# A change to a kernel

A Trainium2 kernel in raw Bass. Each change is traced through the code before it is run; then its result is given, and at the end why.

## The inputs

From the reference program:

~~~python
D_MODEL = 2048
BATCH = 1
SEQ = 256
DEPTH = 1
D_MIX = D_MODEL
DA_WIDTH = D_MIX // 2
DA_HEADS = 8
DA_V_DIM = DA_WIDTH // DA_HEADS
DA_HEAD_DIM = DA_V_DIM // 2
HG_WIDTH = D_MIX - DA_WIDTH
HG_HEADS = 8
HG_V_DIM = HG_WIDTH // HG_HEADS
HG_K_DIM = 128
HG_KEY_WIDTH = HG_HEADS * HG_K_DIM
HG_CHUNK = 64
SPLIT_SIZES = (DA_WIDTH, DA_WIDTH, DA_WIDTH, HG_KEY_WIDTH, HG_KEY_WIDTH, HG_WIDTH, HG_WIDTH)
D_IN = sum(SPLIT_SIZES)
Q_BLOCK = 128
NUM_BUCKETS = 32
MAX_DISTANCE = 128
N_MEM = 256
MEM_HEADS = 4
MEM_HEAD_DIM = D_MODEL // MEM_HEADS
D_FF = 5632
CONV_WIDTH = 3
EPS = 1e-6
CHUNK = 64
HEAD_DIM = 128
D_MIX_2 = D_MODEL
W_A = 6 * HEAD_DIM
W_B = 6 * HEAD_DIM
N_POOL_GROUPS = 4
POOL_WINDOWS = (2, 4, 8, 16)
G_C = HEAD_DIM
W_C = N_POOL_GROUPS * G_C
D_IN_TOT = 3 * W_A + 2 * W_B + W_C
K_SHORT = 3
K_CONFORMER = 31
K_FFN = 3
RMS_EPS = 1e-6
LN_EPS = 1e-5
_drawn_inputs = setup_inputs
def setup_inputs(seed=0):
    out = dict(first_inputs(seed))
    for name, value in second_inputs(seed + 1).items():
        if name != "x":
            out[name + "_2"] = value
    return out
def setup_inputs(seed=0):
    import zlib
    import numpy as np
    out = dict(_drawn_inputs(seed))
    spreads = {}
    factors = {'lam_q1': 8.0,
     'norm_mem_w': 4.077,
     'mem_kv_norm_w': 2.868,
     'conv_b': 3.121,
     'conv_b_bias_2': 6.047,
     'ln_b_bias_2': 8.0,
     'conv_ffn_bias_2': 7.009}
    for name, (base, spread) in spreads.items():
        noise = np.random.default_rng([zlib.crc32(name.encode()), seed]).standard_normal(out[name].shape)
        drawn = base * np.exp(spread * noise) if base else spread * noise
        out[name] = __import__('jax').numpy.asarray(drawn.astype(out[name].dtype))
    for name, factor in factors.items():
        out[name] = (out[name] * factor).astype(out[name].dtype)
    return out
~~~

## The kernel

This version passes the check below. Parts that the changes do not touch are left out, as marked.

~~~python
import concourse.bass as bass
from concourse import mybir
from collections import namedtuple
from contextlib import ExitStack, contextmanager
F32 = mybir.dt.float32
F32R = mybir.dt.float32r
U32 = mybir.dt.uint32
ALU = mybir.AluOpType
ACT = mybir.ActivationFunctionType
AX = mybir.AxisListType.X
P = 128
TOK = 256
DM = 2048
KT = DM // P
FF = 5632
FT = FF // P
# ... lines 17 to 21 left out
CONF_TAPS = 31
WB = 768
SLOTS = 4
# ... lines 25 to 32 left out
BIAS_SCALE = 8.0
LAM_INIT = 0.2
WINDOWS = (2, 4, 8, 16)
NREL = 384
UPAD = 2
PPAD = 16
GPAD = CONF_TAPS - 1
# ... lines 40 to 56 left out
    for n, kind in enumerate(PARTS.get((name, b), "")):
# ... lines 58 to 77 left out
        g.before = found[GEMMS[len(found) - 1][0]] if found else None
# ... lines 79 to 85 left out
STATS = [("hg_fm", 0), ("mem_k", 1), ("mem_q", 0), ("up", 1), ("conf", 0), ("up_2", 1)]
STD_END = [2, 4, 5, 6, 8, 9]
def sum_banks(gemms):
    return [3 + 4 * ((gemms[name].first_block + (n not in (3, 5))) % 2) for n, (name, _) in enumerate(STATS)]
GROUPS = [
    ("in", 8, False), ("mem", 8, False), ("mix_h", 4, True), ("mix_a", 4, True), ("mem_q", 8, False),
    ("mem_o", 8, False), ("up", 8, False), ("down", FT, True), ("in_2", 8, False),
    ("pool", 2, False), ("gated", 3, True), ("conf", 3, False), ("up_2", 8, False), ("down_2", FT, True),
]
def group_plan():
    ready, src, r, s = {}, {}, 0, 0
    for name, n, by_dve in GROUPS:
        ready[name], src[name] = r, s
        r += n
# ... lines 100 to 109 stand in the diff
    ("norm_mix_pre_2", KT), ("norm_mix_post_2", KT), ("norm_ffn_pre_2", KT), ("norm_ffn_post_2", KT),
    ("conv_w", 3 * 2 * FT), ("conv_b", 2 * FT), ("conv_ffn_w_2", 3 * 2 * FT), ("conv_ffn_bias_2", 2 * FT),
    ("conv_a_w_2", 18), ("conv_b_w_2", 6 * CONF_TAPS), ("conv_b_bias_2", 6), ("ln_b_gain_2", 6),
    ("ln_b_bias_2", 6), ("pool_scale_2", 4), ("hg_lb_raw", 16), ("da_subln_w", 1), ("hg_norm_w", 1),
]
PCOL = {}
# ... lines 116 to 119 left out
CONSTS = [
    ("ident", P), ("ones", P), ("inv_count", 4 * PPAD), ("eps", 2),
# ... lines 122 to 133 left out
LEVELS, CARRY, NHG = 0, 7 * P, 7 * P + TOK
class Steps:
    def __init__(self, eng, sem, count=0):
        self.eng, self.sem, self.n, self.off = eng, sem, count, 0
    def inc(self, ins):
        ins.then_inc(self.sem, 1)
        self.n += 1
        return self.n + self.off
    def wait(self, value=None):
        self.eng.wait_ge(self.sem, self.n + self.off if value is None else value)
# ... lines 144 to 151 left out
def build(nc, A):
# ... lines 153 to 156 left out
    with ctx:
        at = [16512]
# ... lines 159 to 166 left out
        def sem(name):
            return ctx.enter_context(nc.semaphore(name))
# ... lines 169 to 190 left out
        KB = 1024
# ... lines 192 to 239 left out
        gated = [(of[:, :, 0], of[:, :, 1]) for of in (gu, gu_2)]
# ... lines 241 to 245 left out
        glu = inside("glu", [P, 6, GPAD + TOK], 32 * KB + Y_AT)
        acc = inside("acc", [P, 6, TOK], 39 * KB)
# ... lines 248 to 251 left out
        px = inside("px", [P, 4, PPAD + TOK], 60 * KB)
# ... lines 253 to 255 left out
        lnz = inside("lnz", [P, 6, TOK], 77 * KB)
# ... lines 257 to 262 left out
        def pc(name, i=0, n=1):
            return par[:, PCOL[name] + i:PCOL[name] + i + n]
        def cc(name, i=0, n=P):
            return con[:, CCOL[name] + i:CCOL[name] + i + n]
# ... lines 267 to 279 left out
        w_pair_made, first_taps, rows_stored, row_loaded = (sem(n) for n in ("w_pair_made", "first_taps", "rows_stored", "row_loaded"))
# ... lines 281 to 289 left out
        dve_steps, act_steps = sem("dve_steps"), sem("act_steps")
# ... lines 291 to 295 left out
        ones_made, square_high, square_split = sem("ones_made"), sem("square_high"), sem("square_split")
        gate_act, forget_made, log_made, cum_made = (sem(n) for n in ("gate_act", "forget_made", "log_made", "cum_made"))
        cum_exp, kdec_exp, kdec_made = sem("cum_exp"), sem("kdec_exp"), sem("kdec_made")
        kdec_turned, kdec_t_done, diff_made, diff_exp = (sem(n) for n in ("kdec_turned", "kdec_t_done", "diff_made", "diff_exp"))
        level_in, level_mm, level_kept = sem("level_in"), sem("level_mm"), sem("level_kept")
        outer_done, state_made, rec_done, rec_copied = (sem(n) for n in ("outer_done", "state_made", "rec_done", "rec_copied"))
# ... lines 302 to 308 stand in the diff
        stored, kk_ready, x_reloaded = sem("stored"), sem("kk_ready"), sem("x_reloaded")
        block = ctx.enter_context(nc.Block())
        LAST_STORES = (3, 0, 2), (5, 2, 2), (7, 4, 2), (8, 6, 1), (9, 7, 1)
        def view_of(u, s):
            n = SLOTS * u + s if isinstance(u, int) else None
            return TOKENS if any(g.token_major and n is not None and g.first_chunk <= n < g.end_chunk for g in GM.values()) else FEATURES
        def end_bank(t, q):
            return y_bank(GM["down_2"], 2 * t + q // 2, q % 2)
        def attention_steps(slots):
            return {k: t for t, k in enumerate(slots)}
# ... lines 319 to 323 left out
        def own_pieces(g, b, k):
            early = lambda p: p.kind == "F" and p.chunks < g.chunks
            return [i for i, p in enumerate(pieces_of(g.name, b)) if p.chunks + SLOTS - early(p) == k and p.chunks < g.chunks]
        def late_pieces(g, b, k, slots):
            if (g.name, b) in PARTS:
                return [i for i, p in enumerate(pieces_of(g.name, b)) if k == SLOTS and p.chunks == g.chunks]
            return [k - SLOTS] if slots is None else slots.get(k, ())
        def run_product(eng, g, split, piece, first=None, extra=None, also=None, slots=None, loops=()):
# ... lines 332 to 405 left out
        def tail(g, piece, at=None):
# ... lines 407 to 421 left out
        def at_slot(slot, fn):
            def go(k):
                if k == slot:
                    fn()
            return go
# ... lines 427 to 442 left out
        def _(sp):
            first_source = 16 * SOURCES["hg_fm"]
            def x_pair(j):
                sp.dma_start(x[:, 2 * j:2 * j + 2], A["x"][:, 2 * j:2 * j + 2]).then_inc(x_loaded[j], 16)
            def first_block(c):
                if c >= SLOTS:
                    sp.wait_ge(chunk_split, c - (SLOTS - 1))
                sp.dma_start(raw[:, c % SLOTS], A["weights"][first_source + c]).then_inc(raw_loaded[c % SLOTS], 16)
            x_pair(0)
            sp.dma_start(raw[:, 0, 0:BANK], A["weights"][first_source, :, 0:BANK]).then_inc(first_loaded, 16)
            sp.dma_start(raw[:, 0, BANK:CW], A["weights"][first_source, :, BANK:CW]).then_inc(raw_loaded[0], 16)
# ... lines 454 to 457 left out
            def whole_chunks(first, end, source=None):
                shift = 0 if source is None else source - first
                with sp.Fori(first // SLOTS, end // SLOTS) as i:
                    for s in range(SLOTS):
                        sp.wait_ge(chunk_split, SLOTS * i + s - (SLOTS - 1))
                        sp.dma_start(raw[:, s], A["weights"][SLOTS * i + (s + shift)]).then_inc(raw_loaded[s], 16)
# ... lines 464 to 507 left out
            for added, pair, pairs in LAST_STORES:
                own = slice(2 * pair, 2 * (pair + pairs))
                sp.wait_ge(end_added, added)
                sp.dma_start(A["out"][:, own], x[:, own]).then_inc(stored, 16)
            sp.wait_ge(stored, 16 * len(LAST_STORES))
        @block.gpsimd
        def _(pool):
            late = slice(PCOL["conv_w"], PCOL["conv_a_w_2"])
            pool.wait_ge(x_loaded[2], 16)
            for early in (slice(PCOL["norm_mix_w"] + KT, late.start), slice(late.stop, NPAR)):
                pool.dma_start(par[:, early], A["params"][:, early]).then_inc(params_loaded, 16)
            pool.dma_start(con[:, :], A["consts"]).then_inc(consts_loaded, 16)
            pool.dma_start(lam_in[:, :, :], A["lam"].partition_broadcast(P)).then_inc(consts_loaded, 16)
# ... lines 521 to 549 left out
            def sums_of_squares(turn, squares):
# ... lines 551 to 556 left out
                TT(sumsq[:, 0], sumsq[:, 0], sumsq[:, 1], ALU.add).then_inc(sums_ready, 1)
# ... lines 558 to 561 left out
            pool.dma_start(relb[0:33, :], A["rel_bias"]).then_inc(table_loaded, 16)
            pool.dma_start(onehot[:, :], A["onehot"]).then_inc(table_loaded, 16)
            pool.dma_start(flip[:, :], A["flip"]).then_inc(table_loaded, 16)
            pool.dma_start(par[:, late], A["params"][:, late]).then_inc(late_params, 16)
            pool.wait_ge(std_ready, STD_END[0])
            pool.dma_start(hg_con[:, :], A["hg_consts"]).then_inc(hg_con_loaded, 16)
# ... lines 568 to 575 left out
            pool.dma_start(mem_x[:, :, :], A["mem"]).then_inc(mem_loaded, 16)
            sums(mem_x, once(mem_loaded))
            pool.wait_ge(operand_ready, READY["mem"] + 8)
            pool.dma_start(x[:, :, :], A["x"]).then_inc(x_reloaded, 16)
# ... lines 580 to 586 left out
            pool.dma_start(pw[:, :, :], A["pool_w"]).then_inc(pool_w_loaded, 16)
# ... lines 588 to 595 left out
        def _(act):
            steps = Steps(act, act_steps)
            def split(u, s):
# ... lines 599 to 601 left out
                nc.scalar.activation(w_hi[view_of(u, s)][:, s], raw[:, s], ACT.Copy).then_inc(hi_rounded, 1)
            def read_out(ins):
                ins.then_inc(act_evac, 1)
# ... lines 605 to 608 left out
            def take_token_major(g, dst, slot):
                def piece(b, i, parity):
# ... lines 611 to 613 left out
                    read_out(nc.scalar.activation(dst(b, i), ps[:, 4 * parity + i], ACT.Copy,
                                                  scale=small[:, 56 + 2 * slot + i // 2:57 + 2 * slot + i // 2]))
                return piece
            def root(n, by_token=False):
                act.wait_ge(sum_done, n + 1)
                slot = STATS[n][1]
                nc.scalar.activation(rstd[:, slot], ps[:, SUM_BANK[n], 0:TOK], ACT.Sqrt, scale=1.0 / DM, bias=cc("eps", 0, 1)).then_inc(std_ready, 1)
                if by_token:
                    nc.scalar.activation(small[:, 56 + 2 * slot:58 + 2 * slot], ps[:, SUM_BANK[n], TOK:TOK + 2], ACT.Sqrt,
                                         scale=1.0 / DM, bias=cc("eps", 0, 1)).then_inc(std_ready, 1)
            def round_pair(j, src, col, ready):
                ready(j)
                for e in range(2):
                    ins = nc.scalar.activation(op_hi[:, 2 * j + e], src[:, 2 * j + e], ACT.Copy, scale=col(2 * j + e))
                ins.then_inc(operand_hi, 1)
# ... lines 629 to 645 left out
            act.dma_start(par[:, norm0], A["params"][:, norm0]).then_inc(norm_loaded, 16)
# ... lines 647 to 652 left out
            nc.scalar.activation(op_hi[:, 0], x[:, 0], ACT.Copy, scale=pc("norm_mix_w", 0)).then_inc(first_tile_hi, 1)
            act.wait_ge(first_loaded, 16)
            nc.scalar.activation(w_hi[FEATURES][:, 0, 0:BANK], raw[:, 0, 0:BANK], ACT.Copy).then_inc(first_rounded, 1)
            nc.scalar.activation(op_hi[:, 1], x[:, 1], ACT.Copy, scale=pc("norm_mix_w", 1)).then_inc(operand_hi, 1)
            act.wait_ge(raw_loaded[0], 16)
            nc.scalar.activation(w_hi[FEATURES][:, 0, BANK:CW], raw[:, 0, BANK:CW], ACT.Copy).then_inc(hi_rounded, 1)
# ... lines 659 to 672 left out
            def bias_out():
                for j in range(4):
                    act.wait_ge(bias_flipped, j + 1)
                    nc.scalar.activation(bias[:, 2 * j:2 * j + 2], results(0, j), ACT.Copy).then_inc(bias_made, 1)
            def rows_out():
                act.wait_ge(rows_turned, 1)
                nc.scalar.activation(post_rows[0:3 * KT, :], ps[0:3 * KT, 5, 0:P], ACT.Copy).then_inc(rows_copied, 1)
            def in_root():
                act.wait_ge(consts_loaded, 32)
                nc.scalar.activation(ones_r[:, :], ones, ACT.Copy).then_inc(ones_made, 1)
# ... lines 683 to 698 left out
            def level_exps(level):
# ... lines 700 to 702 left out
                nc.scalar.activation(v[:, :, 0], v[:, :, 0], ACT.Exp, scale=-1.0).then_inc(diff_exp, 1)
# ... lines 704 to 714 left out
            def kdec_out():
                for j in range(4):
                    act.wait_ge(kdec_turned, j + 1)
                    nc.scalar.activation(r_f[:, 2 * j:2 * j + 2], ps[:, KDEC_BANKS + j].rearrange("p (a t) -> p a t", a=2), ACT.Copy).then_inc(kdec_t_done, 1)
# ... lines 719 to 730 left out
            def square_hi(n, squared, pairs):
                for j in pairs:
                    act.wait_ge(head_sq, 4 * n + j + 1)
                    nc.scalar.activation(sq_high[n][:, 2 * j:2 * j + 2], squared[:, 2 * j:2 * j + 2], ACT.Copy).then_inc(square_high, 1)
            def head_roots(scaled, n, bank0):
                for j in range(4):
                    act.wait_ge(head_mean, 4 * n + j + 1)
                    steps.inc(nc.scalar.activation(scaled[:, 2 * j:2 * j + 2], ps[:, bank0 + j].rearrange("p (a t) -> p a t", a=2), ACT.Ln,
                                                   scale=1.0 / P, bias=cc("eps", 0, 1)))
                for j in range(4):
                    steps.wait()
                    nc.scalar.activation(scaled[:, 2 * j:2 * j + 2], scaled[:, 2 * j:2 * j + 2], ACT.Exp, scale=-0.5).then_inc(head_rstd, 1)
            def head_hi(j, out, at0, stage):
                act.wait_ge(operand_src, SRC[stage] + j + 1)
                nc.scalar.activation(op_hi[:, at0 + 2 * j:at0 + 2 * j + 2], out[:, 2 * j:2 * j + 2], ACT.Copy).then_inc(operand_hi, 1)
            def rec_out(j):
# ... lines 747 to 749 left out
                nc.scalar.activation(r_e[:, 2 * j:2 * j + 2], ps[:, REC_BANKS + j].rearrange("p (a t) -> p a t", a=2), ACT.Copy).then_inc(rec_copied, 1)
# ... lines 751 to 760 left out
            def probs(item):
# ... lines 762 to 764 left out
                for m in range(2):
                    nc.scalar.activation(logit[:, item % 2, m, 0:nk], logit[:, item % 2, m, 0:nk], ACT.Exp,
                                         scale=1.0 / BIAS_SCALE, bias=small[:, 8 + 4 * (item % 2) + m:9 + 4 * (item % 2) + m],
                                         accum_out=small[:, 16 + 4 * (item % 2) + m:17 + 4 * (item % 2) + m]).then_inc(probs_done, 1)
            def turn_out(item, bank0):
# ... lines 770 to 774 left out
                nc.scalar.activation(attn_t[:, item % 2, 0:nk], ps[:, bank0 + 2, 0:nk], ACT.Copy).then_inc(attn_t_done, 1)
            def head_out(h, bank0):
                act.wait_ge(av_done, 2 * h + 2)
                nc.scalar.activation(da_o[:, h], ps[:, bank0 + 3, 0:TOK], ACT.Copy).then_inc(da_copied, 1)
# ... lines 779 to 812 left out
            def memory_attention(turn, t):
                bank0 = memory_banks(turn)
                if 2 <= t < 6:
# ... lines 816 to 820 left out
                    nc.scalar.activation(mp_t[:, h % 2, :, qb * P:(qb + 1) * P],
                                         ps[:, bank0 + 1, 0:TOK].rearrange("p (k t) -> p k t", k=2), ACT.Copy).then_inc(mp_t_done, 1)
# ... lines 823 to 828 left out
                if t in (4, 6):
                    for j in range(2):
                        q = 2 * (2 * turn + (t - 4) // 2) + j
                        act.wait_ge(mpv_done, q + 1)
                        nc.scalar.activation(op_hi[:, 2 * q:2 * q + 2], ps[:, bank0 + 2 + j].rearrange("p (a t) -> p a t", a=2), ACT.Copy).then_inc(operand_hi, 1)
# ... lines 834 to 838 left out
            def feed_forward(g, gd, turn, n, w, bname):
# ... lines 840 to 842 left out
                def taps(b, kind):
# ... lines 844 to 849 left out
                    for t in range(4):
                        ins = nc.scalar.activation(buf[:, t], up[:, t, UPAD:UPAD + TOK], ACT.Identity,
                                                   scale=par[:, bass.ds(PCOL[w] + 4 * FT + kind * FT + t + 4 * b, 1)],
                                                   bias=par[:, bass.ds(PCOL[bname] + kind * FT + t + 4 * b, 1)])
                    ins.then_inc(tap_made, 1)
# ... lines 855 to 857 left out
                def high(b):
                    act.wait_ge(operand_src, s0 + 4 * b + 4)
                    nc.scalar.activation(high_of[:, bass.ds(4 * b, 4)], cv[:, :], ACT.Copy).then_inc(operand_hi, 4)
# ... lines 861 to 875 left out
            def two_roots():
                root(4)
                act.wait_ge(second_square, 1)
                nc.scalar.activation(rstd[:, 1], rstd[:, 1], ACT.Sqrt, scale=1.0 / DM, bias=cc("eps", 0, 1)).then_inc(std_ready, 1)
            def conf_gate(b):
                act.wait_ge(dve_evac, GM["conf"].first_evac + 2 * b + 2)
# ... lines 882 to 886 left out
                    conf_gate(b - 1)
                if (b, k - 2) in CONF_AT:
                    first_tap(b - 1)
            def first_tap(pair):
                act.wait_ge(conf_used, pair + 1)
                for i in (2 * pair, 2 * pair + 1):
# ... lines 893 to 898 stand in the diff
            def pool_out():
                act.wait_ge(pool_mixed, 1)
                for i in range(4):
                    steps.inc(nc.scalar.activation(pa[:, i, PPAD:PPAD + TOK], ps[:, 3 + 4 * (i // 2), (i % 2) * TOK:(i % 2 + 1) * TOK], ACT.Copy,
                                                   scale=pc("pool_scale_2", i)))
                for j in range(2):
                    steps.wait(steps.n - 2 + 2 * j)
                    nc.scalar.activation(y_hi[:, 2 * j:2 * j + 2], pa[:, 2 * j:2 * j + 2, PPAD:PPAD + TOK], ACT.Copy).then_inc(operand_hi, 1)
            def beside_gated(b, k):
                if (b, k) == (1, 5):
                    pool_out()
                if (b, k) == (1, 8):
# ... lines 911 to 916 stand in the diff
                    act.wait_ge(ln_centred, j + 1)
                    nc.scalar.activation(lnz[:, 2 * j:2 * j + 2], acc[:, 2 * j:2 * j + 2], ACT.Square).then_inc(ln_sq, 1)
            def load_table(kind):
                steps.wait()
                steps.inc(nc.scalar.activation(small[:, 62:63], cc("eps", 0, 1), kind))
            def ln_root():
                act.wait_ge(ln_var, 1)
                nc.scalar.activation(hbuf[:, 0, 1], ps[:, LN_BANK, LN_VAR], ACT.Sqrt, scale=1.0 / WB, bias=cc("eps", 1, 1)).then_inc(ln_std, 1)
            def ln_silu():
                for j in range(3):
                    act.wait_ge(ln_scaled, j + 1)
                    for i in (2 * j, 2 * j + 1):
                        steps.inc(nc.scalar.activation(lnz[:, i], acc[:, i], ACT.Silu, scale=pc("ln_b_gain_2", i), bias=pc("ln_b_bias_2", i)))
                    steps.wait()
                    nc.scalar.activation(y_hi[:, 4 + 2 * j:6 + 2 * j], lnz[:, 2 * j:2 * j + 2], ACT.Copy).then_inc(operand_hi, 1)
# ... lines 932 to 939 left out
            def y_root(turn, t):
                act.wait_ge(y_partial, turn + 1)
                act.wait_ge(y_squared, 8 * turn + 7 + t)
                nc.scalar.activation(tok_rstd[:, t:t + 1], tok_sums[:, t, 3:4], ACT.Sqrt, scale=1.0 / DM, bias=tok_bias[:, t:t + 1]).then_inc(y_rooted, 1)
            def y_scale(g, turn, t, pair, end):
                act.wait_ge(y_inverted, 2 * turn + t + 1)
                act.wait_ge(dve_evac, g.first_evac + 2 * ((end - 1) // 2) + t + 1)
                y = y_tok[turn][:, t, pair * TOK:end * TOK]
                nc.scalar.activation(y, y, ACT.Copy, scale=tok_rstd[:, t:t + 1]).then_inc(y_scaled[t], end - pair)
# ... lines 949 to 954 left out
                return go
            def whole(g, hooks, end):
                for n in range(SLOTS, end):
                    split(*divmod(g.first_chunk + n, SLOTS))
                    for hook in hooks:
                        hook(n)
# ... lines 961 to 967 stand in the diff
            y_root(0, 0)
            y_scale(out_2, 0, 0, 0, 6)
            y_scale(out_2, 0, 0, 6, 8)
            y_square(out_2, 0, 3, 1)
            y_root(0, 1)
            def half_pair(t):
# ... lines 974 to 978 left out
                for e in range(2):
                    ins = nc.scalar.activation(op_hi[:, e, ts], x[:, e, ts], ACT.Copy, scale=pc("norm_ffn_pre_2", e))
                ins.then_inc(half_rounded if t == 0 else operand_hi, 1)
            y_scale(out_2, 0, 1, 0, 1)
            half_pair(0)
            y_scale(out_2, 0, 1, 1, 2)
            half_pair(1)
            late_split(0)
            y_scale(out_2, 0, 1, 2, 4)
            up_2_pair(1)
            y_scale(out_2, 0, 1, 4, 6)
            late_split(1)
            up_2_pair(2)
            y_scale(out_2, 0, 1, 6, 8)
# ... lines 993 to 997 left out
            whole(down_2, (last_pieces(GM["up_2"], gate), squares_beside(down_2, 1, half_end(down_2, DOWN_2_CHUNKS)),
                           at_slot(total - 2, lambda: load_table(ACT.Sqrt))), total)
# ... lines 1000 to 1008 left out
        def _(dve):
            steps = Steps(dve, dve_steps)
            upd = Steps(dve, x_updated)
            STT = nc.vector.scalar_tensor_tensor
            TT = nc.vector.tensor_tensor
            TS = nc.vector.tensor_scalar
            def split(u, s):
                dve.wait_ge(hi_rounded, SLOTS * u + (s + 1))
                view = view_of(u, s)
                TT(w_lo[view][:, s], raw[:, s], w_hi[view][:, s].bitcast(F32), ALU.subtract).then_inc(chunk_split, 1)
# ... lines 1019 to 1059 left out
            def rest_of(hi, lo, src, q):
                dve.wait_ge(operand_hi, q + 1)
                TT(lo, src, hi.bitcast(F32), ALU.subtract).then_inc(operand_ready, 1)
            def low_pair(stage, src, col):
                def go(j):
                    dve.wait_ge(operand_hi, READY[stage] + j + 1)
                    for e in range(2):
                        t = 2 * j + e
                        ins = STT(op_lo[:, t], src[:, t], col(t), op_hi[:, t].bitcast(F32), ALU.mult, ALU.subtract)
                    ins.then_inc(operand_ready, 1)
# ... lines 1070 to 1084 left out
            TT(w_lo[FEATURES][:, 0, 0:BANK], raw[:, 0, 0:BANK], w_hi[FEATURES][:, 0, 0:BANK].bitcast(F32), ALU.subtract).then_inc(first_split, 1)
# ... lines 1086 to 1088 left out
            TT(w_lo[FEATURES][:, 0, BANK:CW], raw[:, 0, BANK:CW], w_hi[FEATURES][:, 0, BANK:CW].bitcast(F32), ALU.subtract).then_inc(chunk_split, 1)
# ... lines 1090 to 1097 left out
            def scalars():
                dve.wait_ge(consts_loaded, 32)
                dve.wait_ge(params_loaded, 32)
                for i in range(2):
                    nc.vector.tensor_tensor_reduce(out=r_j[:, i, 0:64], in0=lam_in[:, 2 * i], in1=lam_in[:, 2 * i + 1], scale=1.0, scalar=0.0,
                                                   op0=ALU.mult, op1=ALU.add, accum_out=small[:, i:i + 1]).then_inc(lam_summed, 1)
                steps.inc(TT(small[:, 48:56], raw0, raw1, ALU.max))
                steps.wait()
                TT(small[:, 32:40], raw0, small[:, 48:56], ALU.subtract).then_inc(lb_shifted, 1)
                TT(small[:, 40:48], raw1, small[:, 48:56], ALU.subtract).then_inc(lb_shifted, 1)
# ... lines 1108 to 1128 left out
            def beside_f(b, k):
                if (b, k) == (1, 9):
                    table_out()
                if (b, k) in ((1, 8), (1, 10)):
# ... lines 1133 to 1135 left out
                    for h in range(4) if k == 8 else range(4, HEADS):
                        ins = TS(r_a[:, h], r_kk[:, h], small[:, 40 + h:41 + h], small[:, 32 + h:33 + h], ALU.mult, ALU.add)
                    if k == 10:
                        ins.then_inc(forget_made, 1)
                if (b, k) == (1, 14):
                    dve.wait_ge(forget_made, 1)
                    TS(r_kk[:, :, :], r_a[:, :, :], -1.0, 1.0, ALU.mult, ALU.add).then_inc(kk_ready, 1)
                if (b, k) == (1, 18):
                    dve.wait_ge(log_made, 1)
                    dve.wait_ge(hg_con_loaded, 16)
                    for h in range(HEADS):
                        ins = nc.vector.tensor_tensor_scan(r_c[:, h], hg_con[:, CARRY:CARRY + TOK], r_b[:, h], 0.0, ALU.mult, ALU.add)
                    ins.then_inc(cum_made, 1)
# ... lines 1149 to 1155 left out
            def difference(level):
                half, buf = halves[level], (r_a, r_b)[level % 2]
                whole = lambda ap: ap.rearrange("p h t -> p (h t)").rearrange("p (n k) -> p n k", k=2 * half)
# ... lines 1159 to 1164 left out
                TT(whole(buf[:, :, :]), whole(r_c[:, :, :]), stretch(flat(r_c[:, :, :], half)[:, :, 0, half - 1], 2 * half), ALU.subtract).then_inc(diff_made, 1)
# ... lines 1166 to 1184 left out
            def beside_i(b, k):
                if k == 6:
                    marks["cleared"] = steps.inc(nc.vector.memset(r_h[:, :, :], 0.0))
                if k == 8:
                    dve.wait_ge(cum_made, 1)
                    cum = r_c[:, :, :].rearrange("p h t -> p (h t)").rearrange("p (n c) -> p n c", c=CH)
                    TT(r_b[:, :, :].rearrange("p h t -> p (h t)").rearrange("p (n c) -> p n c", c=CH),
                       stretch(cum[:, :, CH - 1], CH), cum, ALU.subtract).then_inc(cum_made, 1)
# ... lines 1193 to 1215 left out
            def make_state(c):
# ... lines 1217 to 1219 left out
                for h in range(HEADS):
                    u = ps[:, REC_BANKS + 2 * (c % 2) + h // 4, (h % 4) * P:(h % 4 + 1) * P]
                    if c == 0:
                        ins = nc.vector.tensor_copy(state[:, 0, h], u)
                    else:
                        ins = STT(state[:, c, h], state[:, c - 1, h], decay[:, h, c:c + 1], u, ALU.mult, ALU.add)
                ins.then_inc(state_made, 1)
# ... lines 1227 to 1236 left out
            def square_low(n, squared, pairs):
                for j in pairs:
                    dve.wait_ge(square_high, 4 * n + j + 1)
                    sl = slice(2 * j, 2 * j + 2)
                    TT(sq_low[n][:, sl], squared[:, sl], sq_high[n][:, sl].bitcast(F32), ALU.subtract).then_inc(square_split, 1)
            def head_norm(src, out, weight, scaled, n):
                for j in range(4):
                    dve.wait_ge(head_rstd, 4 * n + j + 1)
                    sl = slice(2 * j, 2 * j + 2)
                    ins = STT(out[:, sl], src[:, sl], weight, scaled[:, sl], ALU.mult, ALU.mult)
                    if n:
                        ins.then_inc(operand_src, 1)
# ... lines 1249 to 1255 left out
            def softmax_top(item, bank0):
# ... lines 1257 to 1271 left out
                TS(small[:, c:c + 2], small[:, c + 2:c + 4], -1.0 / BIAS_SCALE, None, ALU.mult).then_inc(negmax_done, 1)
            def softmax_mix(item):
# ... lines 1274 to 1286 left out
                STT(a, logit[:, item % 2, 1, 0:nk], small[:, c + 3:c + 4], a, ALU.mult, ALU.add).then_inc(attn_done, 1)
# ... lines 1288 to 1319 left out
            def memory_attention(turn, t):
                bank0 = memory_banks(turn)
                if t < 4:
# ... lines 1323 to 1328 left out
                    TS(small[:, 8 + item % 2:9 + item % 2], small[:, 12 + item % 2:13 + item % 2], -M_SCALE, None, ALU.mult).then_inc(mneg_done, 1)
                if 1 <= t < 5:
# ... lines 1331 to 1334 left out
                    TS(mp[:, it % 2], mp[:, it % 2], small[:, 20 + it % 2:21 + it % 2], None, ALU.mult).then_inc(mnormed, 1)
# ... lines 1336 to 1346 left out
            def feed_forward(g, gd, turn, n, w, bname):
# ... lines 1348 to 1352 left out
                def scale(b, kind, parity):
# ... lines 1354 to 1356 left out
                def conv(b, kind, tap):
                    buf = (cg, cv)[kind]
                    if tap:
                        dve.wait_ge(tap_made, turn * g.blocks + 2 * b + kind + 1)
                    for t in range(4):
                        if tap == 0:
                            steps.wait(ts[t])
                        ins = STT(buf[:, t], up[:, t, tap:tap + TOK], col(tap, kind, t, b), buf[:, t], ALU.mult, ALU.add)
                        if tap:
                            ts[t] = steps.inc(ins)
                        elif t == 3:
                            ins.then_inc(conv_read, 1)
                def product(b):
# ... lines 1370 to 1372 left out
                def low(b):
                    dve.wait_ge(operand_hi, q0 + 4 * b + 4)
                    TT(low_of[:, bass.ds(4 * b, 4)], cv[:, :], high_of[:, bass.ds(4 * b, 4)].bitcast(F32), ALU.subtract).then_inc(operand_ready, 4)
# ... lines 1376 to 1398 left out
            def add_two(b, kind, k, parity):
# ... lines 1400 to 1404 left out
                at = 8 * b + 4 * kind + 2 * i
                t = x[:, at:at + 2]
                upd.inc(TT(t, results(parity, i), t, ALU.add))
# ... lines 1408 to 1418 left out
            def margins():
                steps.inc(nc.vector.memset(glu[:, :, 0:GPAD], 0.0))
                steps.inc(nc.vector.memset(cvp[:, :, 0:UPAD], 0.0))
                for buf in (px, pa, pb):
                    steps.inc(nc.vector.memset(buf[:, :, 0:PPAD], 0.0))
                steps.wait()
            def conf_out(b):
                g = GM["conf"]
                block_done(g, b)
                if b:
                    dve.wait_ge(conf_used, b)
                for i in range(2):
                    scale_out(ub[:, i], (g.first_block + b) % 2, i, 1)
# ... lines 1432 to 1451 stand in the diff
                if (b, k) in CONF_AT:
# ... lines 1453 to 1466 stand in the diff
                steps.inc(TT(pad(dst, n, 0), pad(src, n, 0), pad(src, n, 1 << n), ALU.add))
                steps.wait()
# ... lines 1469 to 1480 stand in the diff
                block_done(g, b)
                if b:
                    dve.wait_ge(operand_src, SRC["gated"] + b)
                for i in range(3):
                    scale_out(ua[:, i], (g.first_block + b) % 2, i, 1)
            def gated_conv(b):
                dve.wait_ge(dve_evac, GM["gated"].first_evac + 3 * b + 3)
                t = steps.inc(TT(cvp[:, :, UPAD:UPAD + TOK], ua[:, 1], ua[:, 2], ALU.mult))
                steps.wait(t)
                ts = []
                if b:
                    dve.wait_ge(operand_ready, READY["gated"] + b)
                for e in range(2):
                    ts.append(steps.inc(TS(ya[:, e], cvp[:, e, 2:2 + TOK], pc("conv_a_w_2", 12 + 2 * b + e), None, ALU.mult)))
                for tap in (1, 0):
                    for e in range(2):
                        steps.wait(ts[e])
                        ts[e] = steps.inc(STT(ya[:, e], cvp[:, e, tap:tap + TOK], pc("conv_a_w_2", 6 * tap + 2 * b + e), ya[:, e], ALU.mult, ALU.add))
                steps.wait()
                TT(ya[:, :, :], ya[:, :, :], ua[:, 0], ALU.mult).then_inc(operand_src, 1)
            def gated_low(b):
                rest_of(y_hi[:, 10 + 2 * b:12 + 2 * b], y_lo[:, 10 + 2 * b:12 + 2 * b], ya[:, :, :], READY["gated"] + b)
            def final_norm_pair(j):
                if j == 0:
                    dve.wait_ge(operand_ready, READY["in_2"] + 8)
                for e in range(2):
                    ins = STT(x[:, 2 * j + e], x[:, 2 * j + e], pc("final_norm_w", 2 * j + e), rstd[:, 0], ALU.mult, ALU.mult)
                upd.inc(ins)
            def ln_centre():
                dve.wait_ge(ln_mean, 1)
                for j in range(3):
                    t = acc[:, 2 * j:2 * j + 2]
                    STT(t, spread(ps[:, LN_BANK, LN_MEAN], 2), -1.0 / WB, t, ALU.mult, ALU.add).then_inc(ln_centred, 1)
            def ln_scale():
# ... lines 1515 to 1517 left out
                for j in range(3):
                    t = acc[:, 2 * j:2 * j + 2]
                    dve.wait_ge(ln_sq, j + 1)
                    TT(t, t, spread(hbuf[:, 0, 1], 2), ALU.mult).then_inc(ln_scaled, 1)
            def ln_low():
                for j in range(3):
                    rest_of(y_hi[:, 4 + 2 * j:6 + 2 * j], y_lo[:, 4 + 2 * j:6 + 2 * j], lnz[:, 2 * j:2 * j + 2], READY["conf"] + j)
            def beside_gated(b, k):
                if b == 0:
                    if k == 4:
                        take(GM["pool"], lambda b, i: px[:, 2 * i:2 * i + 2, PPAD:PPAD + TOK], 1)(0, 0, GM["pool"].first_block % 2)
                        take(GM["pool"], lambda b, i: px[:, 2 * i:2 * i + 2, PPAD:PPAD + TOK], 1)(0, 1, GM["pool"].first_block % 2)
                    if k == 5:
                        dve.wait_ge(dve_evac, GM["pool"].end_evac)
                    if 5 <= k < 9:
# ... lines 1533 to 1540 stand in the diff
                    if k == 5:
                        gated_conv(0)
                    if k == 6:
                        for j in range(2):
# ... lines 1545 to 1559 stand in the diff
                dve.wait_ge(y_squared, 8 * turn + 2 * h + t + 1)
                cs = slice(h * BANK, (h + 1) * BANK)
                TT(y_tok[turn][:, t, cs], ps[:, y_bank(g, h, t)], w_row[turn][:, cs], ALU.mult).then_inc(dve_evac, 1)
            def y_first_sums(turn):
                dve.wait_ge(y_squared, 8 * turn + 6)
                steps.inc(TT(tok_bias[:, :], tok_sums[:, :, 0], tok_sums[:, :, 1], ALU.add))
                steps.wait()
                steps.inc(TT(tok_bias[:, :], tok_bias[:, :], tok_sums[:, :, 2], ALU.add))
                steps.wait()
                TS(tok_bias[:, :], tok_bias[:, :], 1.0 / DM, EPS, ALU.mult, ALU.add).then_inc(y_partial, 1)
# ... lines 1570 to 1572 left out
            def add_y(turn, pair, pairs=1):
                dve.wait_ge(y_turned, 8 * turn + pair + pairs)
                if turn == 0:
                    dve.wait_ge(x_updated, 8 * 3 + pair + pairs)
                t = x[:, 2 * pair:2 * (pair + pairs)]
                bank = turn_banks(turn)[pair]
                return TT(t, ps[:, bank:bank + pairs].rearrange("p b (e t) -> p (b e) t", e=2), t, ALU.add)
# ... lines 1580 to 1587 left out
                return go
            def whole(g, hooks, end):
                for n in range(SLOTS, end):
                    split(*divmod(g.first_chunk + n, SLOTS))
                    for hook in hooks:
                        hook(n)
# ... lines 1594 to 1603 stand in the diff
                dve.wait_ge(x_updated, 8 * 3 + 1)
                ts = slice(t * P, (t + 1) * P)
                return TT(x[:, 0:2, ts], ps[:, turn_banks(0)[0]].rearrange("p (e t) -> p e t", e=2)[:, :, ts], x[:, 0:2, ts], ALU.add)
            def half_low(t):
                dve.wait_ge(*((half_rounded, 1) if t == 0 else (operand_hi, READY["up_2"] + 1)))
                ts = slice(t * P, (t + 1) * P)
                for e in range(2):
                    ins = STT(op_lo[:, e, ts], x[:, e, ts], pc("norm_ffn_pre_2", e), op_hi[:, e, ts].bitcast(F32), ALU.mult, ALU.subtract)
                if t:
                    ins.then_inc(operand_ready, 1)
            y_inverse(0, 0)
            y_weigh(out_2, 0, 3, 0)
            half_add(0).then_inc(half_added, 1)
            y_inverse(0, 1)
            y_weigh(out_2, 0, 3, 1)
# ... lines 1619 to 1632 left out
            run_halves(dve, GM["up_2"], split, conv, both(by_slot(up_2_pair, SLOTS, range(4, 8)), by_slot(add_pair, SLOTS, range(5, 8)),
                                                          at_slot(9, zeros)), loops=((steps, 4),))
            whole(down_2, (last_pieces(GM["up_2"], conv), weighing_beside(down_2, 1, half_end(down_2, DOWN_2_CHUNKS))), down_2.chunks * down_2.blocks)
            def end_add(t, q, part=slice(0, 4)):
                dve.wait_ge(end_turned[t], q + 1)
                own = x[:, 4 * q + part.start:4 * q + part.stop, t * P:(t + 1) * P]
                TT(own, ps[:, end_bank(t, q)].rearrange("p (e t) -> p e t", e=4)[:, part], own, ALU.add).then_inc(end_added, 1)
# ... lines 1640 to 1652 left out
        def _(pe):
# ... lines 1654 to 1657 left out
            def product(g, hi, lo, ready, at=None):
# ... lines 1659 to 1781 left out
            def beside(n, by_token=False, more=None):
                def at(b, c):
# ... lines 1784 to 1792 left out
            def beside_first(b, c):
# ... lines 1794 to 1797 left out
                if (b, c) == (0, 10):
                    pe.wait_ge(consts_loaded, 32)
                    pe.wait_ge(params_loaded, 32)
                    nc.tensor.transpose(ps[0:3 * KT, 5, 0:P], pc("norm_mix_post_2", 0, 3 * KT), ident).then_inc(rows_turned, 1)
# ... lines 1802 to 2017 left out
            def beside_up(g, n):
                def at(b, c):
# ... lines 2020 to 2032 left out
            def ln_sums(src, half, pairs, done):
                for j in pairs:
                    pe.wait_ge(*((ln_src, 2 * j + 2) if src is acc else (ln_sq, j + 1)))
# ... lines 2036 to 2059 left out
            def product_tokens(g, hi, lo, chunks, ready, at=None):
                ends = half_end(g, chunks)
                by_token = len(chunks) - BY_TOKEN[g.name]
                def rows(n, t):
                    h, pair = chunks[n]
# ... lines 2065 to 2074 left out
                for n, (h, pair) in enumerate(chunks):
# ... lines 2076 to 2081 left out
                    if n < by_token:
                        pe.wait_ge(chunk_split, g.first_chunk + n + 1)
                        if h == 0 or pair not in known:
                            pe.wait_ge(operand_ready, ready(pair))
# ... lines 2086 to 2132 left out
            def beside_up_2():
                sums_at = beside_up(GM["up_2"], 5)
                def at(b, c):
# ... lines 2136 to 2183 left out
def kernel(**inputs):
# ... lines 2185 to 2197 left out
    conf, pool = 3 * WB, 5 * WB
# ... lines 2199 to 2221 left out
    feed, A = {}, {}
    for n, v in arrays.items():
        feed[f"in_{n}"] = np.ascontiguousarray(v)
        A[n] = nc.dram_tensor(f"in_{n}", v.shape, mybir.dt.from_np(v.dtype), kind="ExternalInput").ap()
    A["out"] = nc.dram_tensor("out_x", (P, KT, TOK), F32, kind="ExternalOutput").ap()
# ... lines 2227 to 2230 left out
~~~

## The check

Each version is built for the chip and then run in the instruction-level simulator with its race detector on. The run must end, and the outputs must be finite and agree with the reference within bounds. A version can fail by a data race, a semaphore race, a deadlock, NaN or inf, wrong values, a read of memory that it has not written, or a refusal by the build. The simulator fills memory that was never written with NaN and refuses most reads of bytes that still belong to an earlier tile. The race detector takes semaphore waits and drains, with what follows from them, as order. Queue order serves between TensorE's matmuls and transposes, except in the row-tile case below; on another engine it does not order a compute instruction's write after an earlier compute instruction's read, whatever the distance. It also counts as data races, when nothing orders them, two engines on one PSUM bank and 32-partition quadrant, reads included; two matmuls from different row tiles of one tiling mode into one bank and quadrant; and two Pool instructions in which different Q7 cores both read or both write the same 16 partitions, the cores being counted from each operand's start partition. A wait on an engine's compute instruction covers its earlier compute instructions. Most reads of SBUF or PSUM bytes last written under another tensor's name are refused, padding included.

## Change 1, to the kernel above

~~~diff
--- before.py
+++ after.py
@@ -100,10 +100,28 @@
         s += n if by_dve else 0
     return ready, src
 POOL_ROWS, CONF_ROWS, GATED_ROWS = (0, 1), (2, 3, 4), (5, 6, 7)
-OUT_2_CHUNKS = [(0, 0), (0, 1), (0, 5), (0, 6), (1, 0), (1, 1), (1, 5), (1, 6), (0, 7), (1, 7)] + [(2, r) for r in POOL_ROWS + GATED_ROWS]
+OUT_2_CHUNKS = [(h, r) for h in range(3) for r in POOL_ROWS + GATED_ROWS[:2]] + [(h, GATED_ROWS[2]) for h in range(3)]
+OUT_2_CHUNKS += [(3, r) for r in POOL_ROWS + GATED_ROWS]
 OUT_2_CHUNKS += [(3, r) for r in POOL_ROWS + GATED_ROWS] + [(h, r) for h in range(4) for r in CONF_ROWS]
 DOWN_2_CHUNKS = [(h, r) for h in range(4) for r in range(FT // 2)]
 Y_CHUNKS = OUT_2_CHUNKS, DOWN_2_CHUNKS
+def tap_plan():
+    slots = [("conf", 1, k, "SS") for k in (10, 11)] + [("conf", 2, k, "SS") for k in range(6, 12)] + [("pool", 0, k, "SS") for k in range(6, 12)]
+    slots += [("gated", 0, k, "A") for k in (6, 7, 8)] + [("gated", 0, k, "SA") for k in range(10, 16)]
+    slots += [("gated", 1, k, "SA") for k in range(7, 16)] + [("gated", 2, k, "SA") for k in range(6, 16)]
+    slots += [("out_2", 0, k, kinds) for k, kinds in ((5, "A"), (6, "A"), (7, "A"), (8, "SA"), (9, "SA"), (10, "SS"))]
+    pending = [(pair, tap) for pair in range(3) for tap in range(1, CONF_TAPS)]
+    at, given = {}, []
+    for name, b, k, kinds in slots:
+        for kind in kinds:
+            pair, tap = pending.pop(0)
+            by_act = kind == "A" and tap < CONF_TAPS - 1
+            at.setdefault((name, b, k), []).append((pair, tap, len(given) if by_act else None))
+            if by_act:
+                given.append((name, b, k - 2, pair, tap))
+    assert not pending
+    return at, given
+TAPS_AT, TAPS_GIVEN = tap_plan()
 BY_TOKEN = {"out_2": 3, "down_2": 4}
 PARAMS = [
     ("norm_mix_w", KT), ("norm_mem_w", KT), ("mem_kv_norm_w", KT), ("norm_ffn_w", KT), ("final_norm_w", KT),
@@ -302,7 +320,7 @@
         mlogits_done, mneg_done, mprobs_done, mnormed = (sem(n) for n in ("mlogits_done", "mneg_done", "mprobs_done", "mnormed"))
         mturned, mp_t_done, mpv_done = sem("mturned"), sem("mp_t_done"), sem("mpv_done")
         conv_read, silu_done = sem("conv_read"), sem("silu_done")
-        tap_made = sem("tap_made")
+        tap_made, tap_given, tap_taken = sem("tap_made"), sem("tap_given"), sem("tap_taken")
         conf_used, pool_made, pool_mixed = (sem(n) for n in ("conf_used", "pool_made", "pool_mixed"))
         ln_src, ln_mean, ln_centred, ln_sq, ln_var, ln_std, ln_scaled, ln_read = (
             sem(n) for n in ("ln_src", "ln_mean", "ln_centred", "ln_sq", "ln_var", "ln_std", "ln_scaled", "ln_read"))
@@ -893,6 +911,15 @@
                     nc.scalar.activation(acc[:, i], glu[:, i, 0:TOK], ACT.Identity, scale=pc("conv_b_w_2", i), bias=pc("conv_b_bias_2", i)).then_inc(first_taps, 1)
             run_product(act, GM["conf"], split, nothing, by_slot(in_2_pair, SLOTS + 1, range(6, 8)), also=beside_conf)
             run_product(act, GM["pool"], split, nothing, both(at_slot(SLOTS, lambda: conf_gate(2)), at_slot(SLOTS + 2, lambda: first_tap(2))))
+            def give_tap(name, b, k):
+                for product, (pair, tap) in [(n, (pair, tap)) for n, (*at, pair, tap) in enumerate(TAPS_GIVEN) if tuple(at) == (name, b, k)]:
+                    if product >= 3:
+                        act.wait_ge(tap_taken, product - 2)
+                    act.wait_ge(conf_used, pair + 1)
+                    for e in range(2):
+                        i, q = 2 * pair + e, product % 3
+                        ins = nc.scalar.activation(lnz[:, 2 * q + e], glu[:, i, tap:tap + TOK], ACT.Copy, scale=pc("conv_b_w_2", 6 * tap + i))
+                    ins.then_inc(tap_given, 1)
             def gated_hi(b):
                 act.wait_ge(operand_src, SRC["gated"] + b + 1)
                 nc.scalar.activation(y_hi[:, 10 + 2 * b:12 + 2 * b], ya[:, :, :], ACT.Copy).then_inc(operand_hi, 1)
@@ -911,6 +938,7 @@
                     gated_hi(0)
                 if (b, k) == (2, 7):
                     gated_hi(1)
+                give_tap("gated", b, k)
             run_product(act, GM["gated"], split, nothing, also=beside_gated)
             def ln_square():
                 for j in range(3):
@@ -961,7 +989,7 @@
             out_2, down_2 = GM["out_2"], GM["down_2"]
             keep_back = out_2.chunks * out_2.blocks + SLOTS - BY_TOKEN["out_2"]
             late_split = lambda n: split(*divmod(out_2.first_chunk + keep_back + n, SLOTS))
-            whole(out_2, (at_slot(6, lambda: gated_hi(2)), at_slot(13, ln_square), at_slot(14, lambda: load_table(ACT.Sqrt)), at_slot(15, ln_root),
+            whole(out_2, (lambda n: give_tap("out_2", 0, n), at_slot(7, lambda: gated_hi(2)), at_slot(13, ln_square), at_slot(14, lambda: load_table(ACT.Sqrt)), at_slot(15, ln_root),
                           at_slot(15, lambda: load_table(ACT.Silu)), at_slot(17, ln_silu), squares_beside(out_2, 0, half_end(out_2, OUT_2_CHUNKS)),
                           at_slot(30, lambda: load_table(ACT.Sqrt))), keep_back)
             y_square(out_2, 0, 3, 0)
@@ -1432,20 +1460,29 @@
             def conf_glu(b):
                 dve.wait_ge(conf_gated, b + 1)
                 TT(glu[:, 2 * b:2 * b + 2, GPAD:GPAD + TOK], ub[:, 0], ub[:, 1], ALU.mult).then_inc(conf_used, 1)
-            todo = [(pair, tap, 2 * pair + e) for pair in range(3) for tap in range(1, CONF_TAPS) for e in range(2)]
             tap_done = {}
-            def some_taps(n):
-                for pair, tap, i in todo[:n]:
+            def tap_wait(i):
+                if i in tap_done:
+                    dve.wait_ge(*tap_done[i])
+            def taps_at(name, b, k):
+                for pair, tap, product in TAPS_AT.get((name, b, k), ()):
                     if tap == 1:
-                        dve.wait_ge(first_taps, i + 1)
+                        dve.wait_ge(first_taps, 2 * pair + 2)
+                    if product is None:
+                        for i in (2 * pair, 2 * pair + 1):
+                            tap_wait(i)
+                            ins = STT(acc[:, i], glu[:, i, tap:tap + TOK], pc("conv_b_w_2", 6 * tap + i), acc[:, i], ALU.mult, ALU.add)
+                            if tap < CONF_TAPS - 1:
+                                tap_done[i] = dve_steps, steps.inc(ins)
+                            else:
+                                ins.then_inc(ln_src, 1)
                     else:
-                        steps.wait(tap_done[i])
-                    ins = STT(acc[:, i], glu[:, i, tap:tap + TOK], pc("conv_b_w_2", 6 * tap + i), acc[:, i], ALU.mult, ALU.add)
-                    if tap < CONF_TAPS - 1:
-                        tap_done[i] = steps.inc(ins)
-                    else:
-                        ins.then_inc(ln_src, 1)
-                del todo[:n]
+                        t, q = acc[:, 2 * pair:2 * pair + 2], product % 3
+                        for i in (2 * pair, 2 * pair + 1):
+                            tap_wait(i)
+                            tap_done[i] = tap_taken, product + 1
+                        dve.wait_ge(tap_given, product + 1)
+                        TT(t, t, lnz[:, 2 * q:2 * q + 2], ALU.add).then_inc(tap_taken, 1)
             def beside_conf(b, k):
                 if (b, k) == (1, 6):
                     two_roots()
@@ -1453,14 +1490,13 @@
                     conf_out(b - 1)
                 if (b, k - 1) in CONF_AT:
                     conf_glu(b - 1)
-                if (b == 1 and k > 9) or (b == 2 and k > 5):
-                    some_taps(4)
+                taps_at("conf", b, k)
             run_product(dve, GM["conf"], split, nothing, also=beside_conf,
                         first=both(last_pieces(GM["down"], add_two), by_slot(in_2_pair, SLOTS + 1, range(6, 8)),
                                    at_slot(10, margins)))
             run_product(dve, GM["pool"], split, nothing,
                         both(at_slot(SLOTS, lambda: conf_out(2)), at_slot(SLOTS + 1, lambda: conf_glu(2)),
-                             lambda k: some_taps(4) if k > 5 else None))
+                             lambda k: taps_at("pool", 0, k)))
             pad = lambda buf, lo, back: buf[:, lo:4, PPAD - back:PPAD - back + TOK]
             def window_sums(n):
                 src, dst = (px, pa, pb, pa)[n], (pa, pb, pa, pb)[n]
@@ -1469,12 +1505,11 @@
             def pool_means():
                 for n in range(4):
                     s = (pa if n % 2 == 0 else pb)[:, n, PPAD:PPAD + TOK]
-                    steps.inc(TT(s[:, 0:PPAD], s[:, 0:PPAD], cc("inv_count", n * PPAD, PPAD), ALU.mult))
-                    steps.inc(TS(s[:, PPAD:TOK], s[:, PPAD:TOK], 1.0 / WINDOWS[n], None, ALU.mult))
+                    steps.inc(STT(s[:, 0:PPAD], s[:, 0:PPAD], float(WINDOWS[n]), cc("inv_count", n * PPAD, PPAD), ALU.mult, ALU.mult))
                 steps.wait()
                 for n in range(4):
                     s = (pa if n % 2 == 0 else pb)[:, n, PPAD:PPAD + TOK]
-                    ins = TT(s, s, px[:, n, PPAD:PPAD + TOK], ALU.subtract)
+                    ins = STT(s, s, 1.0 / WINDOWS[n], px[:, n, PPAD:PPAD + TOK], ALU.mult, ALU.subtract)
                 ins.then_inc(pool_made, 1)
             def gated_out(b):
                 g = GM["gated"]
@@ -1533,8 +1568,6 @@
                         window_sums(k - 5)
                     if k == 9:
                         pool_means()
-                    if k > 9:
-                        some_taps(4)
                 if b and k == 4:
                     gated_out(b - 1)
                 if b == 1:
@@ -1545,15 +1578,12 @@
                             rest_of(y_hi[:, 2 * j:2 * j + 2], y_lo[:, 2 * j:2 * j + 2], pa[:, 2 * j:2 * j + 2, PPAD:PPAD + TOK], READY["pool"] + j)
                     if k == 9:
                         gated_low(0)
-                    if k > 6:
-                        some_taps(4)
                 if b == 2:
                     if k == 5:
                         gated_conv(1)
                     if k == 8:
                         gated_low(1)
-                    if k > 5:
-                        some_taps(4)
+                taps_at("gated", b, k)
             run_product(dve, GM["gated"], split, nothing, also=beside_gated)
             def y_weigh(g, turn, h, t):
                 dve.wait_ge(row_loaded, 16 * turn + 16)
@@ -1594,10 +1624,9 @@
             out_2, down_2 = GM["out_2"], GM["down_2"]
             keep_back = out_2.chunks * out_2.blocks + SLOTS - BY_TOKEN["out_2"]
             late_split = lambda n: split(*divmod(out_2.first_chunk + keep_back + n, SLOTS))
-            whole(out_2, (at_slot(SLOTS, lambda: gated_out(2)), at_slot(SLOTS + 1, lambda: gated_conv(2)), at_slot(SLOTS + 3, lambda: gated_low(2)),
-                          lambda n: some_taps({4: 3, 5: 3, 9: 3, 10: 3}.get(n, 4)) if n < 11 else None, at_slot(13, ln_centre), at_slot(16, ln_scale),
+            whole(out_2, (at_slot(SLOTS, lambda: gated_out(2)), at_slot(SLOTS + 2, lambda: gated_conv(2)), at_slot(SLOTS + 5, lambda: gated_low(2)),
+                          lambda n: taps_at("out_2", 0, n), at_slot(13, ln_centre), at_slot(16, ln_scale),
                           at_slot(18, ln_low), by_slot(final_norm_pair, 19, range(8)), weighing_beside(out_2, 0, half_end(out_2, OUT_2_CHUNKS))), keep_back)
-            assert not todo
             add_pair = lambda j: upd.inc(add_y(0, j))
             def half_add(t):
                 dve.wait_ge(*((half_turned, 1) if t == 0 else (y_turned, 1)))
~~~

### Trace

1. Hunks in order.
 - OUT_2_CHUNKS: the first list is rewritten, one `+=` line is added, and the old `+=` line stays. tap_plan is added, giving TAPS_AT and TAPS_GIVEN.
 - Semaphores tap_given and tap_taken are added.
 - ACT: give_tap writes pairs of `lnz` tiles from `glu`. It is called in beside_gated and in the out_2 `whole`, and gated_hi(2) moves from slot 6 to 7.
 - DVE: some_taps and its `todo` list go, and taps_at takes their place. It runs STT on `acc`, or TT of `acc` with `lnz`.
 - pool_means is refolded into STT instructions.
 - out_2 hooks on DVE: gated_conv(2) goes to slot 6, gated_low(2) to slot 9, and `assert not todo` is dropped.

2. OUT_2_CHUNKS, counted. Before: 10 + 5 = 15, then the `+=` line adds 5 + 12, making 32. After: 3 x 4 = 12, plus 3 = 15; the new line `OUT_2_CHUNKS += [(3, r) for r in POOL_ROWS + GATED_ROWS]` adds 5, giving 20. The kept line then adds the same five again plus 12, giving 37. Chunks (3, 0), (3, 1), (3, 5), (3, 6) and (3, 7) therefore appear twice. Does the rest follow the list length? PE does: `for n, (h, pair) in enumerate(chunks)` with `by_token = len(chunks) - BY_TOKEN[g.name]`, which is 34 instead of 29. ACT and DVE use `out_2.chunks * out_2.blocks`, defined in left-out lines. GEMMS is already used at line 78, above the list, so 32 is the likely value, though the lines that define GEMMS are not printed. Taking 32, keep_back is 33, and splits before the late ones bring chunk_split to first_chunk + 33. PE at n = 33 waits for first_chunk + 34. That split comes only from late_split(0), behind `y_square(out_2, 0, 3, 0)`, which needs PE to finish half 3. This is a wait cycle unless the unseen count follows the list.

3. tap_plan, counted. pending holds 3 x 30 = 90 entries. conf block 1: 4. conf block 2: 12, total 16. pool: 12, total 28. gated 0: 3 + 12, total 43. gated 1: 18, total 61. gated 2: 20, total 81. out_2: 1 + 1 + 1 + 2 + 2 + 2 = 9, total 90. `assert not pending` holds, so the build does not stop there.

4. Which entries go to ACT? Kind A with tap < 30.
 - gated 0: indices 28 and 30 qualify (29 is pair 0 tap 30 and stays on DVE). Of 31 to 42, the A entries are 32, 34, ..., 42, which is six. That makes 8 products, 0 to 7.
 - gated 1: indices 43 to 60, A at 44, 46, ..., 60, nine. Index 59 (pair 1 tap 30) is an S. Products 8 to 16.
 - gated 2: 61 to 80, ten A entries. Products 17 to 26.
 - out_2: 81 (k = 5), 82 (k = 6), 83 (k = 7), 85 (k = 8), 87 (k = 9). All are pair 2, taps 22 to 28, all below 30. Products 27 to 31.

5. Is every given product issued? `given.append((name, b, k - 2, pair, tap))` puts each give two slots earlier. gated 0 first needs slot 4, gated 1 slot 5, gated 2 slot 4. Products 8, 17 and so on lie at slots of the same block. The passing code hangs first work on slot SLOTS = 4 (for instance `if k == 4:` in beside_gated), so these slots plausibly occur; run_product's body is left out. For out_2 the gives fall at slots 3, 4, 5, 6 and 7.

6. Slot 3 in out_2: who visits it? ACT's driver is printed:
 `for n in range(SLOTS, end):` with `hook(n)`.
 SLOTS = 4, so n runs 4, 5, ..., 32. The hook is `lambda n: give_tap("out_2", 0, n)`, and give_tap issues only where `tuple(at) == (name, b, k)`. Product 27 carries ("out_2", 0, 3), and no call passes that slot. beside_gated passes the name "gated" only. Product 27 is never issued.

7. Follow the counts. After gated, tap_given = 27, provided all of products 0 to 26 ran. In out_2 ACT issues product 28 at n = 4, 29 at n = 5, 30 at n = 6 and 31 at n = 7, each with `ins.then_inc(tap_given, 1)`. The total reached is 31.
 DVE at n = 5: `dve.wait_ge(tap_given, product + 1)` with product 27 waits for 28. ACT's product 28 supplies that increment. Its own wait is `tap_taken, product - 2` = 26, met once product 25 is taken. DVE passes and adds `lnz` pair 27 % 3 = 0, which still holds product 24: a wrong addend, but no stop. tap_taken becomes 28.
 n = 6: product 28 waits for 29, given by product 29 (tap_taken >= 27, met). n = 7: product 29 waits for 30, given by product 30 (tap_taken >= 28, met). n = 8: product 30 waits for 31, given by product 31 (tap_taken >= 29, met).
 n = 9: product 31 waits for tap_given >= 32. Nothing else increments it in the printed lines. The wait never ends.

8. Is there an unordered access before that? ACT's product 30 overwrites pair 0 after tap_taken >= 28, which DVE sets when its read of pair 0 for product 27 ends. Product 31 overwrites pair 1 after tap_taken >= 29, following the DVE read for product 28. DVE's reads come after the count for a later product, and engine-attached increments cover earlier ACT work by the check's rule. No race comes out of this stretch. It is, however, an off-by-one count rather than a wait that different orders can meet, since only ACT increments tap_given, in program order.

9. What follows the stall? DVE stops at n = 9, before `split` for n = 10. ACT goes on to n = 13, where `ln_square` waits for ln_centred from DVE's ln_centre at slot 13. That never comes. PE starves for chunk_split. Every engine ends waiting.

10. Remaining hunks. pool_means: the first PPAD columns are scaled by W and inv_count, then by 1/W in the subtracting STT, and the rest by 1/W alone; arithmetic agrees with before, and `steps.wait()` stands between. In taps_at the TT on `acc` waits on both tiles' last tap through tap_wait. For a DVE read-after-write a semaphore removes the stale read, as the Trainium skill's VectorE page states, and `tap_done` supplies one. Tap 1 of pair 1 as a TT (index 30) waits `first_taps` at 4. Moving gated_conv(2) to 6, gated_hi(2) to 7 and gated_low(2) to 9 keeps their order. `lnz` at 77 KB is now written earlier; its neighbours' lines are left out.

11. Weighing. The missing give for product 27 rests on printed lines only: tap_given can reach 31 while DVE waits for 32. It binds at out_2 slot 9, well before PE reaches chunk 33 of the 37-long list, whose cycle is a second hang. The stale `lnz` addend would give wrong values, but the run does not end. A host or build refusal over the 37 chunks is possible only in unseen lines. The forecast is a deadlock.

Verdict before the run: it deadlocks (chance of passing: 2 in 100).

### Result

The version deadlocked.

~~~text
DeadlockException: Deadlock detected!
simulate(): machine quiescent with 56 timeline(s) still parked — deadlock:
  core 0 I-1411: parked on SemWait { wait: SyncWait { sync_type: semaphore, id: 130, ant_name: Some("chunk_split"), wait_mode: sem_ge_imm, wait_value: Some(615), wait_reg: None }, receive_overhead_ns: 0 }
  core 0 I-20839: parked on SemWait { wait: SyncWait { sync_type: semaphore, id: 224, ant_name: Some("ln_src"), wait_mode: sem_ge_imm, wait_value: Some(6), wait_reg: None }, receive_overhead_ns: 29 }
~~~

## Trying a fix

Steps 6 and 7 found it. PE's `ln_sums` waits for `ln_src` at 6, pair 2's tap 30, which DVE's stalled slot 9 precedes. `chunk_split` at 615 likely starves behind the same stop; 54 parked timelines are unprinted. Step 2's five repeated chunks must go too.

~~~diff
--- before.py
+++ after.py
@@ -102,5 +102,4 @@
 POOL_ROWS, CONF_ROWS, GATED_ROWS = (0, 1), (2, 3, 4), (5, 6, 7)
 OUT_2_CHUNKS = [(h, r) for h in range(3) for r in POOL_ROWS + GATED_ROWS[:2]] + [(h, GATED_ROWS[2]) for h in range(3)]
-OUT_2_CHUNKS += [(3, r) for r in POOL_ROWS + GATED_ROWS]
 OUT_2_CHUNKS += [(3, r) for r in POOL_ROWS + GATED_ROWS] + [(h, r) for h in range(4) for r in CONF_ROWS]
 DOWN_2_CHUNKS = [(h, r) for h in range(4) for r in range(FT // 2)]
@@ -119,5 +118,5 @@
             at.setdefault((name, b, k), []).append((pair, tap, len(given) if by_act else None))
             if by_act:
-                given.append((name, b, k - 2, pair, tap))
+                given.append((name, b, max(SLOTS, k - 2), pair, tap))
     assert not pending
     return at, given
~~~

Product 27 moves to slot 4, ahead of product 28. They need `tap_taken` at 25 and 26, reached during gated block 2, so no cycle forms and `tap_given` reaches 32. Every other give already lies at slot 4 or later. The list returns to 32 distinct chunks. The remaining risk is unseen: `lnz` is written earlier over possibly shared bytes, and half 2 starts at chunk 8 instead of 10, which may meet a bank still in use. Chance of passing: 77 in 100.

The patched version passed the check.

The run confirms that a visited slot for product 27 and a list without the repeats pass together; the patched version was not run on a chip. The patch cures the fault and adds no wait beyond the two that `give_tap` makes for product 27, giving up one slot of lead for that product. By the count, making the plan's `(5, "A")` an `"S"` would also remove the missing give; that was not run. "Step 2's five repeated chunks must go too" is not proven: no run tested that hunk alone, and the count it rests on is left out.

## Why change 1 failed

A wait is met only if enough increments are ever issued; the count that nobody raises is never met, and this follows from the code. Before the change no such count existed: `some_taps` did every later tap on DVE itself, and ACT made only the first ones.

A chip would be harmed too: the Trainium skill's "Debugging Trainium Hangs" lists unsatisfiable waits as a cause of hangs.

The trace in hindsight. The forecast was right. Step 6 decided it, with step 7's count of 31 against 32; both recount correctly.

Step 9's "PE starves for chunk_split" is likely false: the printed wait on ln_src for 6 fits only ln_sums on PE, so PE is held there. Its "ACT goes on to n = 13" rests on left-out split lines.

Step 5 leaned on run_product's unseen body. Step 2's second hang, from 37 chunks against a likely 32, also rests on an unseen count; the stall comes first, so the first result does not settle it, and the patched version, with 32 chunks, does not test it. Step 7's stale `lnz` addend stays unshown, as the run stops; with the give restored the patched version lacks it.

To carry over. When a plan schedules a producer a fixed number of slots before its consumer, check that every resulting slot is one the producer's loop visits, then compare total increments with the largest count waited for.
